# Order of weight-half splitting and pooling steps among the gate projections and attention in `mix`

A Trainium2 kernel in Tile, reviewed for correctness before it was run.

## The reference

~~~python
import jax, jax.numpy as jnp
from jax import lax
import numpy as np
D_MODEL = 1024
BATCH = 1
SEQ = 256
DEPTH = 2
POOL_WINDOWS = (2, 4, 8, 16)
POOL_WIDTH = 512
POOL_GROUP = POOL_WIDTH // len(POOL_WINDOWS)
N_HEADS = 8
HEAD_DIM = 64
ATTN_WIDTH = N_HEADS * HEAD_DIM
MOBA_BLOCK = 256
MOBA_TOP_K = 3
Q_CHUNK = 64
ROPE_THETA = 10000.0
N_BRANCH = 2
IN_WIDTH = POOL_WIDTH + 3 * ATTN_WIDTH + N_BRANCH * D_MODEL
D_FF = 2816
EPS = 1e-6
NEG = -1e30
kernel_name = "hybrid_pool_moba_macaron"
def rms_norm(x, g):
    xf = x.astype(jnp.float32)
    y = xf * lax.rsqrt(jnp.mean(xf * xf, axis=-1, keepdims=True) + EPS)
    return (y * g.astype(jnp.float32)).astype(x.dtype)
def swiglu(h, w_gate_up, w_down):
    a, b = jnp.split(h @ w_gate_up, 2, axis=-1)
    return (jax.nn.silu(a) * b) @ w_down
def rope(x):
    S, Dh = x.shape[1], x.shape[-1]
    half = Dh // 2
    inv_freq = 1.0 / (ROPE_THETA ** (jnp.arange(half, dtype=jnp.float32) * (2.0 / Dh)))
    ang = jnp.arange(S, dtype=jnp.float32)[:, None] * inv_freq[None, :]
    cos = jnp.cos(ang)[None, :, None, :]
    sin = jnp.sin(ang)[None, :, None, :]
    xf = x.astype(jnp.float32)
    x1, x2 = xf[..., :half], xf[..., half:]
    out = jnp.concatenate([x1 * cos - x2 * sin, x2 * cos + x1 * sin], axis=-1)
    return out.astype(x.dtype)
def multiscale_pool(u, w_grp, scale):
    B, S, _ = u.shape
    G = len(POOL_WINDOWS)
    uf = u.astype(jnp.float32).reshape(B, S, G, POOL_GROUP)
    csum = jnp.concatenate([jnp.zeros((B, 1, G, POOL_GROUP), jnp.float32),
                            jnp.cumsum(uf, axis=1)], axis=1)
    t = jnp.arange(S)
    means = []
    for g, w in enumerate(POOL_WINDOWS):
        lo = jnp.maximum(t + 1 - w, 0)
        cnt = (t + 1 - lo).astype(jnp.float32)
        means.append((csum[:, 1:, g] - csum[:, lo, g]) / cnt[None, :, None])
    pooled = jnp.stack(means, axis=2)
    d = (pooled - uf).astype(u.dtype)
    y = jnp.einsum('bsgc,gcd->bsgd', d, w_grp).reshape(B, S, POOL_WIDTH)
    return y * scale
def moba_attention(q, k, v):
    B, S, H, Dh = q.shape
    nb = -(-S // MOBA_BLOCK)
    pad = nb * MOBA_BLOCK - S
    kp = jnp.pad(k, ((0, 0), (0, pad), (0, 0), (0, 0)))
    vp = jnp.pad(v, ((0, 0), (0, pad), (0, 0), (0, 0)))
    kb = kp.reshape(B, nb, MOBA_BLOCK, H, Dh).transpose(0, 3, 1, 2, 4)
    vb = vp.reshape(B, nb, MOBA_BLOCK, H, Dh).transpose(0, 3, 1, 2, 4)
    kbar = jnp.mean(kb.astype(jnp.float32), axis=3)
    nc = S // Q_CHUNK
    qc = q.reshape(B, nc, Q_CHUNK, H, Dh).transpose(1, 0, 3, 2, 4)
    k_eff = min(MOBA_TOP_K, nb)
    scale = Dh ** -0.5
    bi = jnp.arange(B)[:, None, None, None]
    hi = jnp.arange(H)[None, :, None, None]
    blk_ids = jnp.arange(nb)
    def one_chunk(args):
        qi, ci = args
        q0 = ci * Q_CHUNK
        qblk = q0 // MOBA_BLOCK
        qpos = q0 + jnp.arange(Q_CHUNK)
        gate = jnp.einsum('bhqd,bhnd->bhqn', qi.astype(jnp.float32), kbar)
        gate = jnp.where(blk_ids < qblk, gate, NEG)
        _, sel = lax.top_k(gate, k_eff)
        valid = sel < qblk
        ksel = kb[bi, hi, sel]
        vsel = vb[bi, hi, sel]
        kown = lax.dynamic_index_in_dim(kb, qblk, axis=2, keepdims=False)
        vown = lax.dynamic_index_in_dim(vb, qblk, axis=2, keepdims=False)
        s_sel = jnp.einsum('bhqd,bhqknd->bhqkn', qi, ksel).astype(jnp.float32) * scale
        s_sel = jnp.where(valid[..., None], s_sel, NEG).reshape(B, H, Q_CHUNK, k_eff * MOBA_BLOCK)
        kpos = qblk * MOBA_BLOCK + jnp.arange(MOBA_BLOCK)
        s_own = jnp.einsum('bhqd,bhnd->bhqn', qi, kown).astype(jnp.float32) * scale
        s_own = jnp.where(kpos[None, :] <= qpos[:, None], s_own, NEG)
        p = jax.nn.softmax(jnp.concatenate([s_sel, s_own], axis=-1), axis=-1).astype(v.dtype)
        p_sel = p[..., :k_eff * MOBA_BLOCK].reshape(B, H, Q_CHUNK, k_eff, MOBA_BLOCK)
        p_own = p[..., k_eff * MOBA_BLOCK:]
        return (jnp.einsum('bhqkn,bhqknd->bhqd', p_sel, vsel)
                + jnp.einsum('bhqn,bhnd->bhqd', p_own, vown))
    out = lax.map(one_chunk, (qc, jnp.arange(nc)))
    return out.transpose(1, 0, 3, 2, 4).reshape(B, S, H * Dh)
def hybrid_layer(x, ffn1_norm, ffn1_w_gate_up, ffn1_w_down, mix_norm, w_in, b_gate,
                 pool_w, pool_scale, q_norm, k_norm, w_branch_pool, w_branch_attn, w_out,
                 ffn2_norm, ffn2_w_gate_up, ffn2_w_down):
    B, S, D = x.shape
    x = x + 0.5 * swiglu(rms_norm(x, ffn1_norm), ffn1_w_gate_up, ffn1_w_down)
    h = rms_norm(x, mix_norm)
    z = h @ w_in
    o1 = POOL_WIDTH
    o2 = o1 + ATTN_WIDTH
    o3 = o2 + ATTN_WIDTH
    o4 = o3 + ATTN_WIDTH
    u, q, k, v, gl = z[..., :o1], z[..., o1:o2], z[..., o2:o3], z[..., o3:o4], z[..., o4:]
    y_pool = multiscale_pool(u, pool_w, pool_scale)
    q = rope(rms_norm(q.reshape(B, S, N_HEADS, HEAD_DIM), q_norm))
    k = rope(rms_norm(k.reshape(B, S, N_HEADS, HEAD_DIM), k_norm))
    v = v.reshape(B, S, N_HEADS, HEAD_DIM)
    y_attn = moba_attention(q, k, v)
    gates = jax.nn.sigmoid(gl + b_gate).reshape(B, S, N_BRANCH, D)
    merged = gates[:, :, 0] * (y_pool @ w_branch_pool) + gates[:, :, 1] * (y_attn @ w_branch_attn)
    x = x + merged @ w_out
    x = x + 0.5 * swiglu(rms_norm(x, ffn2_norm), ffn2_w_gate_up, ffn2_w_down)
    return x
def setup_inputs(seed: int = 0) -> dict:
    key = jax.random.key(seed)
    ks = jax.random.split(key, 18)
    f32 = jnp.float32
    def w(k, shape, fan_in):
        return jax.random.normal(k, shape, f32) * (fan_in ** -0.5)
    def gain(k, shape):
        return 1.0 + 0.1 * jax.random.normal(k, shape, f32)
    L = DEPTH
    return {
        "x": jax.random.normal(ks[0], (BATCH, SEQ, D_MODEL), f32),
        "ffn1_norm": gain(ks[1], (L, D_MODEL)),
        "ffn1_w_gate_up": w(ks[2], (L, D_MODEL, 2 * D_FF), D_MODEL),
        "ffn1_w_down": w(ks[3], (L, D_FF, D_MODEL), D_FF),
        "mix_norm": gain(ks[4], (L, D_MODEL)),
        "w_in": w(ks[5], (L, D_MODEL, IN_WIDTH), D_MODEL),
        "b_gate": 0.1 * jax.random.normal(ks[6], (L, N_BRANCH * D_MODEL), f32),
        "pool_w": w(ks[7], (L, len(POOL_WINDOWS), POOL_GROUP, POOL_GROUP), POOL_GROUP),
        "pool_scale": gain(ks[8], (L, POOL_WIDTH)),
        "q_norm": gain(ks[9], (L, HEAD_DIM)),
        "k_norm": gain(ks[10], (L, HEAD_DIM)),
        "w_branch_pool": w(ks[11], (L, POOL_WIDTH, D_MODEL), POOL_WIDTH),
        "w_branch_attn": w(ks[12], (L, ATTN_WIDTH, D_MODEL), ATTN_WIDTH),
        "w_out": w(ks[13], (L, D_MODEL, D_MODEL), D_MODEL),
        "ffn2_norm": gain(ks[14], (L, D_MODEL)),
        "ffn2_w_gate_up": w(ks[15], (L, D_MODEL, 2 * D_FF), D_MODEL),
        "ffn2_w_down": w(ks[16], (L, D_FF, D_MODEL), D_FF),
    }
def reference(x, ffn1_norm, ffn1_w_gate_up, ffn1_w_down, mix_norm, w_in, b_gate,
              pool_w, pool_scale, q_norm, k_norm, w_branch_pool, w_branch_attn, w_out,
              ffn2_norm, ffn2_w_gate_up, ffn2_w_down):
    for l in range(DEPTH):
        x = hybrid_layer(x, ffn1_norm[l], ffn1_w_gate_up[l], ffn1_w_down[l], mix_norm[l],
                         w_in[l], b_gate[l], pool_w[l], pool_scale[l], q_norm[l], k_norm[l],
                         w_branch_pool[l], w_branch_attn[l], w_out[l],
                         ffn2_norm[l], ffn2_w_gate_up[l], ffn2_w_down[l])
    return x
_drawn_inputs = setup_inputs
def setup_inputs(seed=0):
    import zlib
    import numpy as np
    out = dict(_drawn_inputs(seed))
    spreads = {}
    factors = {'q_norm': 4.418, 'k_norm': 4.238}
    for name, (base, spread) in spreads.items():
        noise = np.random.default_rng([zlib.crc32(name.encode()), seed]).standard_normal(out[name].shape)
        drawn = base * np.exp(spread * noise) if base else spread * noise
        out[name] = __import__('jax').numpy.asarray(drawn.astype(out[name].dtype))
    for name, factor in factors.items():
        out[name] = (out[name] * factor).astype(out[name].dtype)
    return out
~~~

## The kernel before

This version gave wrong values:

~~~text
output 0 (1, 256, 1024): relative error 8.361e-01 (under 2e-2 is asked for); farthest at (0, 218, 827): -4.541262626647949 for 2.58205246925354
~~~

~~~python
from contextlib import ExitStack
import numpy as np
import concourse.bass as bass
import concourse.tile as tile
from concourse import mybir
from concourse._compat import with_exitstack
F32 = mybir.dt.float32
F32R = mybir.dt.float32r
AF = mybir.ActivationFunctionType
OP = mybir.AluOpType
AX = mybir.AxisListType
PSUM = bass.MemoryType.PSUM
P = 128
D = 1024
S = 256
L = 2
NK = D // P
DFF = 2816
NF = DFF // P
NH = 8
DH = 64
GW = 512
WINDOWS = (2, 4, 8, 16)
THETA = 10000.0
EPS = 1e-6
HALF = 8 * P
NEG = -1e30
BAND = P + 16
NU = L * (2 * (NF + NF // 2) + 24)
PAD = 16
PIECES = ((0, 1), (1, 2), (2, 3), (3, 4), (4, 6), (6, 8))
C_G1, C_GM, C_G2, C_BG, C_PS, NG = 0, 8, 16, 24, 40, 44
@with_exitstack
def trunk_kernel(ctx: ExitStack, tc: tile.TileContext, x_in, w_in, pw_in, qkn_in, rope_in, mask_in, band_in, out):
    nc = tc.nc
    ctx.enter_context(nc.allow_low_precision("float32r parts of exactly split float32 operands"))
    const = ctx.enter_context(tc.tile_pool(name="const", bufs=1))
    raws = ctx.enter_context(tc.tile_pool(name="raws", bufs=4))
    parts = ctx.enter_context(tc.tile_pool(name="parts", bufs=6))
    acts = ctx.enter_context(tc.tile_pool(name="acts", bufs=1))
    tmp = ctx.enter_context(tc.tile_pool(name="tmp", bufs=2))
    small = ctx.enter_context(tc.tile_pool(name="small", bufs=4))
    pmm = ctx.enter_context(tc.tile_pool(name="pmm", bufs=2, space=PSUM))
    four = ExitStack()
    def quarter(name):
        return pat.tile([P, 2, S], F32, name=name, tag="at")
    def half_psum(n):
        nonlocal pat
        four.close()
        pat = four.enter_context(tc.tile_pool(name="pat", bufs=n, space=PSUM))
    pat = None
    half_psum(4)
    ctx.push(four)
    act = nc.scalar.activation
    tt = nc.vector.tensor_tensor
    stt = nc.vector.scalar_tensor_tensor
    keep = tc.keep_in_program_order
    def mm(*args, **kw):
        return keep(nc.tensor.matmul(*args, **kw))
    def banks(pool, name):
        return pool.tile([P, 2, 2, S], F32, name=name, tag="mm" if pool is pmm else "at2")
    n_unit = [0]
    ahead = []
    def unit():
        if not ahead:
            request()
        return ahead.pop(0)
    def request(then=(), put=lambda i: i):
        if n_unit[0] == NU:
            return
        raw, hi, lo = buffers()
        u = n_unit[0]
        n_unit[0] += 1
        n = HALF if u < 4 else 2 * HALF
        for c in range(0, 2 * HALF, n):
            nc.sync.dma_start(raw[:, c:c + n], w_in[u, :, c:c + n])
        for h in range(2):
            split(raw[:, h * HALF:(h + 1) * HALF], hi[h], lo[h], put)
            for t, ps in then[h:h + 1]:
                drain(t, ps, put)
                for f in range(4 + 2 * h, 6 + 2 * h):
                    square_x(f, put)
        ahead.append((hi, lo))
    def buffers():
        raw = raws.tile([P, 2 * HALF], F32, name="raw", tag="raw")
        hi = [parts.tile([P, HALF], F32R, name="hi", tag="hi") for _ in range(2)]
        lo = [parts.tile([P, HALF], F32R, name="lo", tag="lo") for _ in range(2)]
        return raw, hi, lo
    def split(w, hi, lo, put=lambda i: i):
        put(act(hi, w, AF.Copy))
        put(tt(lo, w, hi.bitcast(F32), op=OP.subtract))
    def blk(z, b, n=1):
        c = b * P % HALF
        return z[b * P // HALF][:, c:c + n * P]
    def steps(z):
        if len(z.shape) == 3:
            z = z.rearrange("p a s -> p (a s)")
        return z.rearrange("p (s a c) -> p a s c", a=4, c=4)
    def prod(ps, w, xk, first, last):
        return mm(steps(ps), lhsT=w, rhs=steps(xk), start=first, stop=last)
    def chain(ps, hi, lo, b, xk, first, last):
        prod(ps, blk(hi, b), xk, first, False)
        return prod(ps[:, 0, :], blk(lo, b), xk[:, 0, :], False, last)
    def chain3(ps, hi, lo, b, xs, first=True, last=True):
        for i, xk in enumerate(xs):
            prod(ps, blk(hi, b + i), xk[:, 0, :], first and i == 0, False)
            prod(ps, blk(hi, b + i), xk[:, 1, :], False, False)
            prod(ps, blk(lo, b + i), xk[:, 0, :], False, last and i == len(xs) - 1)
    def columns(w, ps, ks):
        for k in ks:
            for j in range(2):
                chain(ps[j] if isinstance(ps, list) else ps[:, j], *w, 2 * k + j, hk[k], k == 0, k == NK - 1)
    def columns_high(w, ps, ks, single=False):
        hi, lo = w
        bs = [(k, j, ps[j] if isinstance(ps, list) else ps[:, j]) for k in ks for j in range(2)]
        for k, j, d in bs:
            if single:
                prod(d[:, 0, :], blk(hi, 2 * k + j), hk[k][:, 0, :], k == 0, False)
            else:
                prod(d, blk(hi, 2 * k + j), hk[k], k == 0, False)
        for k, j, d in bs:
            prod(d[:, 0, :], blk(lo, 2 * k + j), hk[k][:, 0, :], False, k == NK - 1)
        if single:
            for k, j, d in bs:
                prod(d[:, 1, :], blk(hi, 2 * k + j), hk[k][:, 1, :], False, False)
    def sum_pair(w, other=None, at=0, ps=None):
        ps = ps or banks(pmm, "ps")
        columns(w, ps, range(at))
        if other:
            other()
        columns(w, ps, range(at, NK))
        return ps
    def pair(w, t, other=None, at=0, ps=None):
        ps = sum_pair(w, other, at, ps)
        request()
        drain(t, ps)
    def drain(t, ps, put=lambda i: i):
        put(act(t, ps[:, :, 1, :], AF.Copy))
        put(tt(t, ps[:, :, 0, :], t, op=OP.add))
    def pairs(ws, ts):
        pss = [banks(pmm, "ps"), banks(pmm, "ps"), [quarter("pe") for _ in range(2)]]
        for a, b in PIECES:
            for w, ps in zip(ws, pss):
                columns_high(w, ps, range(a, b), a == 0 and w is ws[0])
        request(list(zip(ts[:2], pss)), keep)
        for j, pe in enumerate(pss[2]):
            keep(act(ts[2][:, j, :], pe[:, 1, :], AF.Copy))
            keep(tt(ts[2][:, j, :], pe[:, 0, :], ts[2][:, j, :], op=OP.add))
    def halves(d, v, put=lambda i: i):
        put(act(d[:, 0, :], v, AF.Copy))
        put(tt(d[:, 1, :], v, d[:, 0, :].bitcast(F32), op=OP.subtract))
    gx = acts.tile([P, L * NG + NK * S + 8], F32, name="gx")
    gain = gx[:, :L * NG].rearrange("p (l c) -> p l c", l=L)
    x = gx[:, L * NG:L * NG + NK * S].rearrange("p (k s) -> p k s", s=S)
    eps = const.tile([P, 1], F32, name="eps")
    qkn = const.tile([P, L, 2, 2 * DH], F32, name="qkn")
    ones = const.tile([P, P], F32, name="ones")
    nc.vector.memset(ones, 1.0)
    one_r = const.tile([P, P], F32R, name="one_r")
    keep(nc.scalar.dma_start(gx[:, :L * NG + S], x_in[:, :L * NG + S]))
    keep(nc.gpsimd.dma_start(gx[:, L * NG + S:L * NG + 2 * S], x_in[:, L * NG + S:L * NG + 2 * S]))
    w3 = [buffers() for _ in range(3)]
    keep(act(one_r, ones, AF.Copy))
    keep(nc.scalar.dma_start(w3[0][0][:, 4 * P:6 * P], w_in[0, :, 4 * P:6 * P]))
    busy = quarter("busy")[:, 0, :P]
    unit_c = nc.const_aps.tensor(1.0, [P, P], F32)
    for _ in range(8):
        mm(busy, lhsT=unit_c, rhs=unit_c, start=True, stop=True)
    nc.vector.memset(eps, EPS)
    ident = const.tile([P, P], F32, name="ident")
    keep(nc.gpsimd.memset(ident, 0.0))
    mask = const.tile([P, P], F32, name="mask")
    rope = const.tile([P, 2, 2, DH], F32, name="rope")
    NW = len(WINDOWS)
    uT = const.tile([P, NW, PAD + S], F32, name="uT")
    inv = const.tile([P, NW, PAD], F32, name="inv")
    for g, w in enumerate(WINDOWS):
        keep(nc.gpsimd.memset(inv[:, g, w - 1:], 1.0 / w))
        for t in range(w - 1):
            keep(nc.gpsimd.memset(inv[:, g, t:t + 1], 1.0 / (t + 1)))
    keep(nc.gpsimd.affine_select(out=ident, in_=ident, compare_op=OP.not_equal, fill=1.0, base=0,
                                 pattern=[[-1, P]], channel_multiplier=1))
    keep(nc.gpsimd.dma_start(gx[:, L * NG + 2 * S:L * NG + 4 * S], x_in[:, L * NG + 2 * S:L * NG + 4 * S]))
    for t in range(PAD):
        keep(nc.gpsimd.memset(uT[:, :, t:t + 1], 0.0))
    hx = acts.tile([P, NK, 2, S], F32R, name="hx")
    hk = [hx[:, k] for k in range(NK)]
    acc = acts.tile([P, S], F32, name="acc")
    def split_x(f, l, col, put=lambda i: i):
        g = gain[:, l, col + f:col + f + 1]
        put(act(hx[:, f, 0, :], x[:, f, :], AF.Copy, scale=g))
        put(stt(hx[:, f, 1, :], x[:, f, :], g, hx[:, f, 0, :].bitcast(F32), op0=OP.mult, op1=OP.subtract))
    def square_x(f, put=lambda i: i):
        if f == 0:
            put(act(acc, x[:, f, :], AF.Square))
        else:
            sq = small.tile([P, S], F32, name="sq", tag="sq", bufs=2)
            put(act(sq, x[:, f, :], AF.Square))
            put(tt(acc, acc, sq, op=OP.add))
    def prep(f, l, col, put=lambda i: i):
        split_x(f, l, col, put)
        square_x(f, put)
    def rsqrt(r, ss, inv):
        n = r.shape[-1]
        h = small.tile([P, n], F32, name="h", tag=f"nh{n}", bufs=1)
        nc.vector.tensor_scalar(h, ss, inv, EPS, op0=OP.mult, op1=OP.add)
        act(r, ss, AF.Abs_reciprocal_sqrt, scale=inv, bias=eps)
        a = small.tile([P, n], F32, name="a", tag=f"nt{n}", bufs=1)
        stt(a, r, -0.5, r, op0=OP.mult, op1=OP.mult)
        tt(a, a, h, op=OP.mult)
        stt(r, a, 1.5, r, op0=OP.add, op1=OP.mult)
    def by_token(r):
        dg = small.tile([P, 2, P], F32, name="dg", tag="sg", bufs=2)
        tt(dg, bc2(ident), r.rearrange("p (t s) -> p t s", t=2), op=OP.mult)
        rt = small.tile([P, 2], F32, name="rt", tag="rt", bufs=2)
        nc.vector.tensor_reduce(rt, dg, axis=AX.X, op=OP.add)
        return rt
    def factor_parts(put=lambda i: i):
        ar = small.tile([P, 2, S], F32R, name="ar", tag="dr", bufs=1)
        halves(ar, acc, put)
        return ar
    def factor_sums(ar):
        ss = quarter("ss")[:, 0]
        for j in range(2):
            prod(ss, one_r, ar[:, j, :], j == 0, j == 1)
        return ss
    def factor_end(ss, put=lambda i: i):
        r = small.tile([P, S], F32, name="r", tag="r", bufs=2)
        h, a = (small.tile([P, S], F32, name=n, tag="sq", bufs=2) for n in "ha")
        put(nc.vector.tensor_scalar(h, ss, 1.0 / D, EPS, op0=OP.mult, op1=OP.add))
        put(act(r, ss, AF.Abs_reciprocal_sqrt, scale=1.0 / D, bias=eps))
        put(stt(a, r, -0.5, r, op0=OP.mult, op1=OP.mult))
        put(tt(a, a, h, op=OP.mult))
        put(stt(r, a, 1.5, r, op0=OP.add, op1=OP.mult))
        return r
    def bc2(a):
        return a.unsqueeze(1).to_broadcast([P, 2, a.shape[-1]])
    def ffn(after, n0=0, end=False, more=None):
        gs = []
        for n, m in (("ga", 8), ("gc", 8), ("gb", NF - 16)):
            g = acts.tile([P, m, 2, S], F32R, name=n, tag=n)
            gs.extend(g[:, i] for i in range(m))
        abs_ = []
        hold = acts.tile([P, NK, 2, S], F32, name="hold", tag="gates")
        def wide():
            i = len(abs_)
            abs_.append((i, hold[:, i] if i < NK else tmp.tile([P, 2, S], F32, name="ab", tag="t512", bufs=5)))
            return abs_[-1][1]
        r = []
        if n0:
            pairs([unit() for _ in range(n0)], [wide() for _ in range(n0)])
            last = wide(), sum_pair(unit())
        else:
            ws = [unit() for _ in range(2)]
            ts = [wide() for _ in range(2)]
            pss = [banks(pmm, "ps") for _ in range(2)]
            for u, k0, k1 in ((0, 0, 6), (1, 0, 4), (0, 6, NK)) if more else ((0, 0, 7), (1, 0, 2), (0, 7, NK), (1, 2, 4)):
                columns(ws[u], pss[u], range(k0, k1))
            if more:
                ar = factor_parts(keep)
                drain(ts[0], pss[0], keep)
                more()
            else:
                drain(ts[0], pss[0])
                r.append(factor_end(factor_sums(factor_parts())))
            columns(ws[1], pss[1], range(4, NK))
            if more:
                r.append(factor_end(factor_sums(ar)))
            drain(ts[1], pss[1])
        def scale(j, put=lambda z: z):
            put(tt(abs_[j][1], abs_[j][1], bc2(r[0]), op=OP.mult))
        def gated(j):
            return abs_[j][1][:, 0, :], abs_[j][1][:, 1, :], small.tile([P, S], F32, name="sg", tag="sg", bufs=2)
        def finish(j):
            a, b, sg = gated(j)
            act(sg, a, AF.Silu)
            tt(sg, sg, b, op=OP.mult)
            halves(gs[j], sg)
        done = 0
        if n0:
            in_order(n0 + 1, last, wide, r, scale, gated, gs)
        for i in range(2, NF + 1) if not n0 else ():
            if i < NF:
                pair(unit(), wide())
            todo = range(done, min(done + 2, i) if i < NF else NF)
            done = todo.stop
            for j in todo:
                scale(j)
                finish(j)
        for b in range(NK * NF):
            f, k = divmod(b, NF)
            if b % 16 == 0:
                hi, lo = unit()
            if k == 0:
                ps = quarter("ps")
            if f < NK - 1 or not end:
                chain(ps, hi, lo, b % 16, gs[k], k == 0, k == NF - 1)
            elif k < NF - 5:
                chain(ps, hi, lo, b % 16, gs[k], k == 0, k == NF - 6)
            else:
                if k == NF - 5:
                    add_x(f, ps)
                    ps = quarter("ps")
                chain3(ps[:, 0, :], hi, lo, b % 16, gs[k:k + 1], k == NF - 5, k == NF - 1)
            if k == NF - 1:
                add_x(f, ps, f < NK - 1 or not end)
                after(f)
    def in_order(n, last, wide, r, scale, gated, gs):
        def opened():
            raw, hi, lo = buffers()
            nc.sync.dma_start(raw, w_in[n_unit[0]])
            n_unit[0] += 1
            keep(act(hi[0], raw[:, :HALF], AF.Copy))
            return raw, hi, lo
        def low(h):
            keep(tt(lo[h], raw[:, h * HALF:(h + 1) * HALF], hi[h].bitcast(F32), op=OP.subtract))
        def silu(js):
            zs = [gated(j) for j in js]
            for a, _, t in zs:
                keep(act(t, a, AF.Silu))
            return zs
        def times(zs):
            for _, b, t in zs:
                keep(tt(t, t, b, op=OP.mult))
        def parts_of(js, zs):
            for j, (_, _, t) in zip(js, zs):
                halves(gs[j], t, keep)
        request((), keep)
        ar = factor_parts(keep)
        ss = []
        js = new = range(0)
        nxt = None
        for i in range(n, NF):
            ps = sum_pair(unit(), (lambda: ss.append(factor_sums(ar))) if i == n else None, 2 if i == n else 0)
            raw, hi, lo = nxt or opened()
            drain(*last, keep)
            keep(act(hi[1], raw[:, HALF:], AF.Copy))
            low(0)
            low(1)
            ahead.append((hi, lo))
            last = wide(), ps
            if i == n:
                r.append(factor_end(ss[0], keep))
            zs = silu(js)
            nxt = opened()
            times(zs)
            new = range(js.stop, min(js.stop + 2, i))
            for j in new:
                scale(j, keep)
            parts_of(js, zs)
            js = new
        raw, hi, lo = nxt
        zs = silu(js)
        drain(*last, keep)
        keep(act(hi[1], raw[:, HALF:], AF.Copy))
        times(zs)
        low(0)
        for j in range(js.stop, NF):
            scale(j, keep)
        parts_of(js, zs)
        js = range(js.stop, NF)
        zs = silu(js)
        times(zs)
        parts_of(js, zs)
        low(1)
        ahead.append((hi, lo))
        request((), keep)
    def add_x(f, ps, two=True):
        t = x[:, f, :]
        if two:
            t = small.tile([P, S], F32, name="t", tag="sg", bufs=2)
            act(t, ps[:, 1, :], AF.Copy)
            stt(t, t, 0.5, x[:, f, :], op0=OP.mult, op1=OP.add)
        keep(stt(x[:, f, :], ps[:, 0, :], 0.5, t, op0=OP.mult, op1=OP.add))
    def tokens(mid=None):
        pt = pmm.tile([P, 2, GW], F32, name="pt", tag="mm")
        for kh in range(2):
            hi, lo = unit()
            for t in range(2):
                if kh and t and mid:
                    mid()
                ts = slice(t * P, (t + 1) * P)
                for kk in range(4):
                    k = kh * 4 + kk
                    wh, wl = blk(hi, 4 * kk, 4), blk(lo, 4 * kk, 4)
                    prod(pt[:, t], hx[:, k, 0, ts], wh, k == 0, False)
                    prod(pt[:, t, :S], hx[:, k, 0, ts], wl[:, :S], False, False)
                    prod(pt[:, t], hx[:, k, 1, ts], wh, False, False)
                    prod(pt[:, t, S:], hx[:, k, 0, ts], wl[:, S:], False, k == NK - 1)
        return pt
    def normed(pt, rt, name):
        z = acts.tile([P, 2, GW], F32, name=name, **({"tag": "v"} if name == "v" else {"tag": "tok", "bufs": 2}))
        for t in range(2):
            act(z[:, t, :], pt[:, t], AF.Copy, scale=rt[:, t:t + 1])
        return z
    def norm_rope(z, g, w, scaled):
        zh = z.rearrange("p t (h d) -> p t h d", d=DH)
        z3 = z.rearrange("p t (h d) -> p (t h) d", d=DH)
        wh = w.rearrange("p t (h d) -> p t h d", d=DH)
        ms = small.tile([P, 2 * NH], F32, name="ms", tag="ms", bufs=2)
        act(w, z, AF.Square)
        nc.vector.tensor_reduce(ms, w.rearrange("p t (h d) -> p (t h) d", d=DH), axis=AX.X, op=OP.add)
        ri = small.tile([P, 2 * NH], F32, name="ri", tag="ri", bufs=2)
        rsqrt(ri, ms, 1.0 / DH)
        ca = small.tile([P, 2, DH], F32, name="ca", tag="ca", bufs=2)
        cb = small.tile([P, 2, DH], F32, name="cb", tag="cb", bufs=2)
        keep(tt(ca, rope[:, 0, :, :], bc2(g[:, :DH]), op=OP.mult))
        keep(tt(cb, rope[:, 1, :, :], bc2(g[:, DH:]), op=OP.mult))
        h2 = DH // 2
        if scaled:
            tt(z3, z3, ri.unsqueeze(2).to_broadcast([P, 2 * NH, DH]), op=OP.mult)
        for o in range(2):
            tt(wh[:, :, :, o * h2:(o + 1) * h2], zh[:, :, :, (1 - o) * h2:(2 - o) * h2],
               cb[:, :, o * h2:(o + 1) * h2].unsqueeze(2).to_broadcast([P, 2, NH, h2]), op=OP.mult)
        tt(zh, zh, ca.unsqueeze(2).to_broadcast([P, 2, NH, DH]), op=OP.mult)
        tt(z, z, w, op=OP.add)
        if not scaled:
            nc.vector.tensor_scalar(ri, ri, DH ** -0.5, None, op0=OP.mult)
        return ri
    def to_features(z, zT):
        tp = banks(pat, "tp").rearrange("p t a (b c) -> p t (a b) c", c=P)
        for t in range(2):
            for p in range(NH // 2):
                keep(nc.tensor.transpose(tp[:, t, p, :], z[:, t, p * P:(p + 1) * P], ident))
        for t in range(2):
            act(zT[:, :, t * P:(t + 1) * P], tp[:, t], AF.Copy)
    def scores(qT, kT, p, sc, qs, ks):
        for h in range(2):
            hs = slice(h * DH, (h + 1) * DH)
            mm(sc[:, h], lhsT=qT[hs, p, qs], rhs=kT[hs, p, ks], start=True, stop=True)
    LOW, HIGH = slice(S, 3 * P), slice(0, S)
    def low_mask(low, pp):
        keep(tt(pp[:, :, :, LOW], low, mask.unsqueeze(1).unsqueeze(1).to_broadcast([P, 4, 2, P]), op=OP.add))
    def by_pair(z):
        return z.rearrange("p (a h) -> p a h", h=2)
    def largest(nb, i, at):
        for p in range(2):
            dg = at[:, :, p, P:]
            keep(tt(dg, dg, bc2(mask), op=OP.add))
        keep(nc.vector.tensor_reduce(by_pair(nb[:, 1, 4 * i:4 * i + 4]), at.rearrange("p h a s -> p a h s"),
                                     axis=AX.X, op=OP.max))
    def low_largest(nb, pp):
        keep(nc.vector.tensor_reduce(by_pair(nb[:, 0]), pp[:, :, :, LOW], axis=AX.X, op=OP.max))
    def shift(nb, i, rq):
        z = nb[:, :, 4 * i:4 * i + 4]
        keep(stt(z, z, -1.0, rq.rearrange("p (t h) -> p t h", t=2)[:, :, 4 * i:4 * i + 4], op0=OP.mult, op1=OP.mult))
    def exponentials(at, p, pr, rq, nb):
        rp = rq.rearrange("p (t h) -> p t h", t=2)
        su = small.tile([P, 2, 2], F32, name="su", tag="su")
        for h in range(2):
            n = 2 * p + h
            for t, c, z in ((0, LOW, pr[:, h, LOW]), (1, HIGH, at[:, h])):
                keep(act(pr[:, h, c], z, AF.Exp, scale=rp[:, t, n:n + 1], bias=nb[:, t, n:n + 1],
                         accum_out=su[:, t, h:h + 1]))
        return su
    def quotients(pr, su):
        keep(nc.vector.reciprocal(su, su))
        for t, c in enumerate((LOW, HIGH)):
            n = c.stop - c.start
            keep(tt(pr[:, :, c], pr[:, :, c], su[:, t, :].unsqueeze(2).to_broadcast([P, 2, n]), op=OP.mult))
    def by_key(z, pr, c):
        for h in range(2):
            keep(nc.tensor.transpose(z[:, h], pr[:, h, c * P:(c + 1) * P], ident))
    def values(pT, v, p, y):
        for i, t, c in ((0, 0, 2), (1, 0, 0), (1, 1, 1)):
            for s in range(2):
                h = 2 * p + s
                mm(y[s * DH:(s + 1) * DH, i], lhsT=v[:, t, h * DH:(h + 1) * DH],
                   rhs=pT[:, s, c * P:(c + 1) * P], start=t == 0, stop=t == i)
    def by_half(z):
        return z.rearrange("p (i c) -> p i c", c=P)
    def mix(l, after):
        ss = []
        pt = tokens(lambda: ss.append(factor_sums(factor_parts())))
        r = factor_end(ss[0])
        rt = by_token(r)
        half_psum(2)
        q = normed(pt, rt, "q")
        k = normed(tokens(), rt, "k")
        rows = acts.tile([P, 2, 2, GW], F32, name="rows", tag="gc")
        qk = acts.tile([P, 12, S], F32, name="qk", tag="gb")
        qT, kT, pw = qk[:, :4, :], qk[:, 4:8, :], qk[:, 8:10, :].rearrange("p a (b c) -> p (a b) c", c=P)
        nc.sync.dma_start(pw, pw_in[l])
        pwr = [tmp.tile([P, NW, P], F32R, name="pl", tag="t512", bufs=5) for _ in range(2)]
        act(pwr[0], pw, AF.Copy)
        tt(pwr[1], pw, pwr[0].bitcast(F32), op=OP.subtract)
        dd = []
        gates = acts.tile([P, NK, 2, S], F32, name="gates", tag="gates")
        hb = small.tile([P, NG - C_BG], F32, name="hb", tag="hb", bufs=1)
        keep(nc.vector.tensor_scalar(hb, gain[:, l, C_BG:], 0.5, None, op0=OP.mult))
        rh = small.tile([P, 2], F32, name="rh", tag="rh", bufs=1)
        nc.vector.tensor_scalar(rh, rt, 0.5, None, op0=OP.mult)
        def gate(f, other=None, at=0, ps=None):
            return sum_pair(unit(), other, at, ps)
        def end_gate(f, ps):
            drain(gates[:, f], ps, keep)
            keep(tt(gates[:, f], gates[:, f], bc2(r), op=OP.mult))
        def open_gate(f):
            for j in range(2):
                c = j * NK + f
                keep(act(gates[:, f, j, :], gates[:, f, j, :], AF.Tanh, scale=0.5, bias=hb[:, c:c + 1]))
        def project_u():
            us = [unit() for _ in range(2)]
            for g in range(0, NW, 2):
                ps = banks(pmm, "ps")
                for k in range(NK):
                    for j in range(2):
                        chain(ps[:, j], *us[k // 4], k % 4 * 4 + g + j, hk[k], k == 0, k == NK - 1)
                z = uT[:, g:g + 2, PAD:]
                drain(z, ps)
                tt(z, z, bc2(r), op=OP.mult)
        def pool_diff():
            room = gates.rearrange("p f a s -> p (f a s)")[:, 6 * S:]
            W = PAD + S
            sums = room[:, :NW * S].rearrange("p (g s) -> p g s", s=S)
            a = room[:, NW * S:NW * S + 3 * W].rearrange("p (g s) -> p g s", s=W)
            b = room[:, NW * S + 3 * W:NW * S + 5 * W].rearrange("p (g s) -> p g s", s=W)
            src, n = uT, NW
            for i, dst in enumerate((a, b, a, None)):
                h = 1 << i
                if n > 1:
                    lo = 2 * h - 1
                    dst = dst[:, :n - 1]
                    keep(tt(dst[:, :, lo:], src[:, 1:, lo:], src[:, 1:, lo - h:W - h], op=OP.add))
                keep(tt(sums[:, i, :], src[:, 0, PAD:], src[:, 0, PAD - h:W - h], op=OP.add))
                if n > 1:
                    src, n = dst, n - 1
                yield
            e = room[:, NW * S + 5 * W:][:, :NW * PAD].rearrange("p (g s) -> p g s", s=PAD)
            keep(tt(e, sums[:, :, :PAD], inv, op=OP.mult))
            keep(tt(e, e, uT[:, :, PAD:2 * PAD], op=OP.subtract))
            for g, w in enumerate(WINDOWS):
                z = uT[:, g, PAD:]
                keep(stt(z, sums[:, g, :], 1.0 / w, z, op0=OP.mult, op1=OP.subtract))
            keep(nc.vector.tensor_copy(uT[:, :, PAD:2 * PAD], e))
            yield
            for g in range(0, NW, 2):
                z = acts.tile([P, 2, 2, S], F32R, name="dd", tag="tok", bufs=2)
                halves(z.rearrange("p g a s -> p a g s"), uT[:, g:g + 2, PAD:], keep)
                dd.extend(z[:, j] for j in range(2))
                yield
        def pool_map(g, yp):
            for i, (w, h) in enumerate(((0, 0), (0, 1), (1, 0))):
                prod(yp, pwr[w][:, g, :], dd[g][:, h, :], i == 0, i == 2)
        def map_end(g, yp):
            sc = hb[:, C_PS - C_BG + g:C_PS - C_BG + g + 1]
            hi, lo = pk[g][:, 0, :], pk[g][:, 1, :]
            keep(act(hi, yp, AF.Copy, scale=sc))
            keep(stt(lo, yp, sc, hi.bitcast(F32), op0=OP.mult, op1=OP.subtract))
        def heads_end(p, y):
            keep(act(by_half(yk[p][:, 0, :]), y, AF.Copy))
            keep(tt(by_half(yk[p][:, 1, :]), y, by_half(yk[p][:, 0, :]).bitcast(F32), op=OP.subtract))
        rq = norm_rope(q, qkn[:, l, 0], rows[:, 0], False)
        v = normed(tokens(), rh, "v")
        norm_rope(k, qkn[:, l, 1], rows[:, 1], True)
        to_features(q, qT)
        project_u()
        pp = acts.tile([P, 4, 2, GW], F32, name="pp", tag="ga")
        yp = acts.tile([P, 8, 2, S], F32R, name="yp", tag="gc")
        yk, pk = ([yp[:, i] for i in range(a, a + 4)] for a in (0, 4))
        def flat():
            return banks(pat, "at").rearrange("p h a s -> p h (a s)")
        begun = []
        def next_half(low=True):
            if not begun:
                raw = raws.tile([P, 2 * HALF], F32, name="raw", tag="raw")
                nc.sync.dma_start(raw, w_in[n_unit[0]])
                n_unit[0] += 1
                begun.append((raw, [], []))
            raw, hi, lo = begun[0]
            h = len(hi)
            hi.append(parts.tile([P, HALF], F32R, name="hi", tag="hi"))
            keep(act(hi[h], raw[:, h * HALF:(h + 1) * HALF], AF.Copy))
            if low:
                half_low()
        def half_low():
            raw, hi, lo = begun[0]
            h = len(lo)
            lo.append(parts.tile([P, HALF], F32R, name="lo", tag="lo"))
            keep(tt(lo[h], raw[:, h * HALF:(h + 1) * HALF], hi[h].bitcast(F32), op=OP.subtract))
            if h:
                begun.clear()
                ahead.append((hi, lo))
        ats, two, low = [], [], []
        def by_block(z):
            return z.rearrange("p h a (b c) -> p (a b) h c", c=P)
        nb = small.tile([P, 2, 8], F32, name="nb", tag="nb")
        def score():
            low.append(banks(pmm, "low"))
            for p in range(4):
                scores(qT, kT, p, by_block(low[0])[:, p], slice(0, P), slice(0, P))
            for p in range(4):
                if p % 2 == 0:
                    two.append(flat().rearrange("p h (a s) -> p h a s", s=S))
                ats.append(two[-1][:, :, p % 2])
                scores(qT, kT, p, ats[p], slice(P, S), slice(0, S))
        def turn():
            low.append(banks(pmm, "low"))
            for p in range(4):
                by_key(by_block(low[1])[:, p], pp[:, p], 2)
            ats[:] = [z[:, :, p] for z in [flat().rearrange("p h (a s) -> p h a s", s=S) for _ in range(2)]
                      for p in range(2)]
            for p in range(4):
                for c in range(2):
                    by_key(ats[p][:, :, c * P:(c + 1) * P], pp[:, p], c)
        def finish():
            half_psum(4)
            ats[:] = [z[:, p, :] for z in [quarter("at") for _ in range(4)] for p in range(2)]
            for p in range(4):
                values(pp[:, p], v, p, by_half(ats[p]))
            for p in range(4):
                pool_map(p, ats[4 + p])
        def expo(p):
            return exponentials(ats[p], p, pp[:, p], rq, nb)
        to_features(k, kT)
        for _ in range(3):
            request()
        pool = pool_diff()
        ps = gate(0, score, NK // 2)
        for _ in range(2):
            next(pool)
        next_half()
        low_mask(by_block(low[0]), pp)
        largest(nb, 0, two[0])
        low_largest(nb, pp)
        shift(nb, 0, rq)
        next_half(False)
        end_gate(0, ps)
        half_low()
        ps = gate(1, ps=low[0])
        su = [expo(0)]
        largest(nb, 1, two[1])
        shift(nb, 1, rq)
        next_half(False)
        end_gate(1, ps)
        su.append(expo(1))
        open_gate(0)
        quotients(pp[:, 0], su[0])
        half_low()
        quotients(pp[:, 1], su[1])
        next_half()
        ps = gate(2)
        end_gate(2, ps)
        next_half()
        su.append(expo(2))
        quotients(pp[:, 2], su[2])
        next_half()
        ps = gate(3)
        end_gate(3, ps)
        su.append(expo(3))
        open_gate(1)
        quotients(pp[:, 3], su[3])
        open_gate(2)
        next(pool)
        next_half()
        ps = gate(4)
        end_gate(4, ps)
        next_half()
        open_gate(3)
        ps = gate(5, turn, NK // 4)
        keep(act(pp[:, :, :, LOW], by_block(low[1]), AF.Copy))
        next_half()
        open_gate(4)
        for p in range(4):
            keep(act(pp[:, p, :, HIGH], ats[p], AF.Copy))
        for _ in pool:
            pass
        end_gate(5, ps)
        next_half()
        open_gate(5)
        ps = gate(6, finish, NK // 2, low[1])
        for p in range(4):
            heads_end(p, by_half(ats[p]))
        for p in range(4):
            map_end(p, ats[4 + p])
        next_half()
        end_gate(6, ps)
        open_gate(6)
        next_half()
        last = sum_pair(unit())
        for _ in range(4):
            next_half()
        drain(gates[:, 7], last, keep)
        mt = acts.tile([P, NK, 2, S], F32R, name="mk", tag="ga")
        mk = [mt[:, i] for i in range(NK)]
        def mixed(f, ps):
            mg = tmp.tile([P, 2, S], F32, name="mg", tag="t512", bufs=5)
            for j in range(2):
                keep(act(mg[:, j, :], ps[j][:, 1, :], AF.Copy))
            for j in range(2):
                keep(tt(mg[:, j, :], ps[j][:, 0, :], mg[:, j, :], op=OP.add))
            keep(stt(mg, gates[:, f], 1.0, mg, op0=OP.add, op1=OP.mult))
            return mg
        ws, mgs = [], []
        for f in range(NK):
            if f % 2 == 0:
                ws.append(unit())
                ps = [quarter("two") for _ in range(2)]
            else:
                ps = banks(pmm, "two")
                ps = [ps[:, j] for j in range(2)]
            for j in range(2):
                for k in range(4):
                    chain(ps[j], *ws[f // 2], f % 2 * 8 + j * 4 + k, (pk, yk)[j][k], k == 0, k == 3)
            mgs.append(mixed(f, ps))
            if f:
                halves(mk[f - 1], mgs[f - 1][:, 0, :], keep)
            keep(tt(mgs[f][:, 0, :], mgs[f][:, 0, :], mgs[f][:, 1, :], op=OP.add))
            if f == 1:
                keep(tt(gates[:, 7], gates[:, 7], bc2(r), op=OP.mult))
            if f == 2:
                for j in range(2):
                    c = j * NK + 7
                    keep(act(gates[:, 7, j, :], gates[:, 7, j, :], AF.Tanh, scale=0.5, bias=hb[:, c:c + 1]))
            if f in (0, 1, 2, 5, 6, 7):
                next_half()
        halves(mk[-1], mgs[-1][:, 0, :], keep)
        for _ in range(2):
            next_half()
        ws, sums = [], []
        def project(f, k0=0, k1=NK):
            if f % 2 == k0 == 0:
                ws.append(unit())
            if k0 == 0:
                sums.append(quarter("ps"))
            ps = sums[f]
            for k in range(k0, k1):
                chain(ps, *ws[f // 2], f % 2 * 8 + k, mk[k], k == 0, k == NK - 1)
            if k1 == NK:
                t = small.tile([P, S], F32, name="t", tag="sg", bufs=2)
                keep(act(t, ps[:, 1, :], AF.Copy))
                keep(tt(x[:, f, :], ps[:, 0, :], x[:, f, :], op=OP.add))
                keep(tt(x[:, f, :], x[:, f, :], t, op=OP.add))
                if f in (0, 1, 2, 4, 5, 7):
                    next_half()
                after(f)
        for step in (*((f, 0, 5) for f in range(3)), *((f, 5, 7) for f in range(3)), *((f, 7) for f in range(3)), *((f,) for f in range(3, NK))):
            project(*step)
        next_half()
        return next_half
    for a, b in PIECES:
        if a > 3:
            c, d = L * NG + a * S, L * NG + b * S
            keep(nc.sync.dma_start(gx[:, c:d], x_in[:, c:d]))
        for u, (raw, hi, lo) in enumerate(w3):
            if (a, u) != (2, 0):
                keep(nc.sync.dma_start(raw[:, 2 * a * P:2 * b * P], w_in[u, :, 2 * a * P:2 * b * P]))
            if a == 0 and u == 0:
                keep(nc.vector.tensor_copy(hi[0][:, :2 * P], raw[:, :2 * P]))
                keep(act(hx[:, 0, 0, :], x[:, 0, :], AF.Copy, scale=gain[:, 0, C_G1:C_G1 + 1]))
                keep(tt(lo[0][:, :2 * P], raw[:, :2 * P], hi[0][:, :2 * P].bitcast(F32), op=OP.subtract))
                keep(stt(hx[:, 0, 1, :], x[:, 0, :], gain[:, 0, C_G1:C_G1 + 1], hx[:, 0, 0, :].bitcast(F32),
                         op0=OP.mult, op1=OP.subtract))
                continue
            if u == 0:
                for f in range(a, b):
                    split_x(f, 0, C_G1, keep)
            split(raw[:, 2 * a * P:2 * b * P], blk(hi, 2 * a, 2 * (b - a)), blk(lo, 2 * a, 2 * (b - a)), keep)
        for f in {4: (0, 1), 6: (2, 3)}.get(a, ()):
            square_x(f, keep)
    n_unit[0] = 3
    ahead.extend(w[1:] for w in w3)
    runs = {2: (0, 3), 4: (3, 5), 6: (5, 7), 7: (7, 8)}
    def store(f):
        if f in runs:
            a, b = runs[f]
            nc.sync.dma_start(out[:, a:b, :], x[:, a:b, :])
    for l in range(L):
        ffn(lambda f: prep(f, l, C_GM), 3 if l == 0 else 0)
        if l == 0:
            for d, z in ((rope, rope_in), (mask, mask_in), (qkn, qkn_in)):
                keep(nc.sync.dma_start(d, z))
        more = mix(l, lambda f: prep(f, l, C_G2, keep))
        if l + 1 < L:
            ffn(lambda f: prep(f, l + 1, C_G1), more=more)
        else:
            ffn(store, end=True, more=more)
def _feat(a):
    return a.reshape(-1, P).T
def _blocks(w, m):
    return w.reshape(w.shape[0] // P, P, -1, m).transpose(2, 1, 0, 3)
def _ffn_units(gu, dn):
    a, b = _blocks(gu[:, :DFF], P), _blocks(gu[:, DFF:], P)
    up = np.stack([a, b], axis=3).reshape(NF, P, 16 * P)
    d = _blocks(dn, P).transpose(1, 0, 2, 3).reshape(P, -1, 16 * P).transpose(1, 0, 2)
    return [up, d]
def _weights(i, l):
    w = i["w_in"][l]
    units = _ffn_units(i["ffn1_w_gate_up"][l], i["ffn1_w_down"][l])
    for c in (1, 2, 3, 0):
        z = _blocks(w[:, c * GW:(c + 1) * GW], GW)[0]
        units.append(z.reshape(P, 2, 16 * P).transpose(1, 0, 2))
    g = _blocks(w[:, 4 * GW:], P).reshape(2, NK, P, NK * P)
    units.append(g.reshape(2, NK, P, NK, P).transpose(1, 2, 3, 0, 4).reshape(NK, P, 16 * P))
    br = np.stack([_blocks(i["w_branch_pool"][l], P), _blocks(i["w_branch_attn"][l], P)], axis=2)
    for z in (br, _blocks(i["w_out"][l], P)):
        units.append(z.reshape(4, 2, P, 8 * P).transpose(0, 2, 1, 3).reshape(4, P, 16 * P))
    return units + _ffn_units(i["ffn2_w_gate_up"][l], i["ffn2_w_down"][l])
def _gains(i, l):
    return np.concatenate(
        [_feat(i[n][l]) for n in ("ffn1_norm", "mix_norm", "ffn2_norm", "b_gate", "pool_scale")], axis=1)
def _head_gains(i, l):
    g = [np.concatenate([i[n][l], i[n][l][DH // 2:], i[n][l][:DH // 2]]) for n in ("q_norm", "k_norm")]
    return np.tile(np.stack(g)[None], (P, 1, 1))
def _rope():
    half = DH // 2
    inv = (1.0 / (np.float32(THETA) ** (np.arange(half, dtype=np.float32) * np.float32(2.0 / DH)))).astype(np.float32)
    ang = np.arange(S, dtype=np.float32)[:, None] * inv[None, :]
    c, s = np.cos(ang), np.sin(ang)
    t = np.stack([np.concatenate([c, c], 1), np.concatenate([-s, s], 1)])
    return t.reshape(2, 2, P, DH).transpose(2, 0, 1, 3).astype(np.float32)
def _band():
    ti, to = np.arange(S)[:, None], np.arange(S)[None, :]
    o = np.zeros((P, len(WINDOWS), BAND + P), np.float32)
    for g, w in enumerate(WINDOWS):
        m = ((ti <= to) & (ti > to - w)) / np.minimum(to + 1, w) - (ti == to)
        o[:, g, :BAND] = m[:P, :BAND]
        o[:, g, BAND:] = m[P:, P:]
    return o
def kernel(**inputs):
    import concourse.bacc as _bacc
    from concourse.bass_utils import run_bass_kernel_spmd as _run
    i = {n: np.asarray(a) for n, a in inputs.items()}
    arrays = {
        "x": np.concatenate(
            [_gains(i, l) for l in range(L)] + [i["x"][0].T.reshape(NK, P, S).transpose(1, 0, 2).reshape(P, -1)], axis=1),
        "w": np.concatenate([u for l in range(L) for u in _weights(i, l)], axis=0),
        "pw": i["pool_w"].transpose(0, 2, 1, 3),
        "qkn": np.stack([_head_gains(i, l) for l in range(L)], axis=1),
        "rope": _rope(),
        "mask": np.where(np.arange(P)[None, :] <= np.arange(P)[:, None], 0.0, NEG).astype(np.float32),
        "band": _band(),
    }
    nc = _bacc.Bacc("TRN2", target_bir_lowering=False, num_devices=1)
    args = []
    for n in arrays:
        arrays[n] = np.ascontiguousarray(arrays[n])
        args.append(nc.dram_tensor(n, arrays[n].shape, mybir.dt.from_np(arrays[n].dtype), kind="ExternalInput").ap())
    args.append(nc.dram_tensor("out_0_dram", (P, NK, S), F32, kind="ExternalOutput").ap())
    with tile.TileContext(nc) as tc:
        trunk_kernel(tc, *args)
    r = _run(nc, [arrays], core_ids=[0])
    o = r.results[0]["out_0_dram"]
    return np.ascontiguousarray(o.transpose(1, 0, 2).reshape(D, S).T)[None]
~~~

## The change

The change re-times vector and scalar work inside `mix` so that the tensor engine waits less between the gate projections. Around gate 0 the subtraction that forms the first low weight part moves behind the score mask and maxima, so the first exponentials can start sooner. Around gates 4 and 5 two pooling steps run earlier, the remaining pooling steps move ahead of the copies of the transposed probabilities, and the next weight half moves behind them. The arithmetic and the number of weight units stay the same.

~~~diff
--- before.py
+++ after.py
@@ -618,16 +618,17 @@
         pool = pool_diff()
         ps = gate(0, score, NK // 2)
         for _ in range(2):
             next(pool)
-        next_half()
+        next_half(False)
         low_mask(by_block(low[0]), pp)
         largest(nb, 0, two[0])
         low_largest(nb, pp)
         shift(nb, 0, rq)
         next_half(False)
         end_gate(0, ps)
-        half_low()
+        for _ in range(2):
+            half_low()
         ps = gate(1, ps=low[0])
         su = [expo(0)]
         largest(nb, 1, two[1])
         shift(nb, 1, rq)
@@ -654,18 +655,21 @@
         next(pool)
         next_half()
         ps = gate(4)
         end_gate(4, ps)
-        next_half()
+        next_half(False)
         open_gate(3)
+        for _ in range(2):
+            next(pool)
+        half_low()
         ps = gate(5, turn, NK // 4)
         keep(act(pp[:, :, :, LOW], by_block(low[1]), AF.Copy))
-        next_half()
         open_gate(4)
+        for _ in pool:
+            pass
         for p in range(4):
             keep(act(pp[:, p, :, HIGH], ats[p], AF.Copy))
-        for _ in pool:
-            pass
+        next_half()
         end_gate(5, ps)
         next_half()
         open_gate(5)
         ps = gate(6, finish, NK // 2, low[1])
~~~

## The check

The check is the build for the chip, then a run in the instruction-level simulator with its race detector on. The run must end, and the outputs must be finite and agree with the reference within bounds. The ways it can end:

A. it passes
B. a data race: two accesses to the same memory (SBUF, PSUM or DRAM) that nothing orders, a PSUM bank conflict among them
C. a semaphore race: a wait that different increments can meet, or an increment or clear that is not ordered with a wait and can change what the wait sees
D. deadlock or hang: instructions wait on each other for ever, whether the build finds the cycle, the simulator stops, or the run times out
E. NaN or inf turns up in an output or on the way
F. wrong values: finite, but they differ from the reference by more than the check allows
G. a read of memory that was never written or still holds another tile's data, or an access out of bounds
H. the build refuses the kernel: no space, an operand or instruction that the hardware rules do not allow, or a check of the builder such as low-precision accumulation
I. the chip stops the program with an error

## The review, before the run

**Weight halves.** The first `next_half(False)` opens a raw tile and `hi[0]`, and the second adds `hi[1]`. The two `half_low()` calls then make `lo[0]` and `lo[1]`, clear `begun` and append to `ahead`.

After three `request()` calls and `gate(0)`, two units are ahead, and this pair makes three before `gate(1)` pops. Around gate 4, `next_half()` has already made `lo[0]`. The new `next_half(False)` plus `half_low()` therefore completes that unit before `gate(5)`. The next unit is still split by two `next_half()` calls before `gate(6)`. Unit order and count are unchanged.

**Slots and deadlock.** `parts` holds six `hi` and six `lo`, which is three units. The early `hi[0]` takes gate 0's first half, free after k = 0..3. `hi[1]` waits for gate 0's last matmuls, as it did before. Neither `score` nor gate 0 needs those tiles, so no cycle forms. The four `raw` slots suffice, since a raw is held only slightly longer.

**PSUM.** `gate(1, ps=low[0])` writes after `low_mask` has read that tile, in tracked program order. Each `ps[:, j]` is 512 fp32, one bank, so the k = 0 start covers one bank only. The HIGH copies still precede `finish`, which closes and reopens `pat`. The `dd` tiles reuse the `tok` slots of `q` and `k`, whose transposes are done, and they are complete before `pool_map` reads them. These places are safe.

**Shared storage of pooling and gates.** This place deserves the least trust. `pool_diff` takes its scratch from `gates.rearrange("p f a s -> p (f a s)")[:, 6 * S:]`. One gate occupies 2·S = 512 floats, so the scratch begins at 1536, which is exactly `gates[:, 3]`.

| Scratch | Flat range | Gate storage |
|---|---|---|
| `sums[0]`, `sums[1]` | 1536..2047 | gate 3 |
| `sums[2]`, `sums[3]` | 2048..2559 | gate 4 |
| `a`, `b`, `e` | 2560..3983 | gates 5 to 7 |

Only gates 0 to 2 may be drained while pooling is live. The generator yields after i = 0, 1, 2, 3, once after the `e`/`uT` step, and twice for `dd`. The new code runs it in this order:

1. Two `next(pool)` after `gate(0)` write `sums[0]` and `sums[1]`.
2. `end_gate(3, ps)` drains into `gates[:, 3]` and overwrites both.
3. One `next(pool)` writes `sums[2]` into `gates[:, 4, 0]`.
4. `end_gate(4, ps)` overwrites `sums[2]`.
5. `open_gate(3)` puts tanh values where `sums[0]` and `sums[1]` were.
6. Two `next(pool)` write `sums[3]` over the finished logits in `gates[:, 4, 1]`, then consume all four sums in `stt(z, sums[:, g, :], 1.0 / w, z, ...)`.
7. `open_gate(4)` takes tanh of a 16-token sum of u as the attention gate of feature block 4.

Three of the four pooling groups therefore use gate data instead of window sums. The attention gate for features 512..639 is wrong as well. This happens in both layers.

The overlap lies inside one tile, so dependency tracking orders the conflicting accesses in program order. It reports no race, and every byte read has been written. The values stay finite.

The earlier version has the same collision: `end_gate(3)` and `end_gate(4)` also ran before pooling finished. That is enough to explain its 0.836 error. The change brings steps i = 3 and `e` forward only to after `end_gate(4)`. To be sound, the sums must be consumed before `end_gate(3)`, or live in other storage. `end_gate(5)` comes after the generator is exhausted, so `a`, `b` and `e` are not hit.

**Numerics elsewhere.** The exact hi/lo splits, the softmax shift and the masks are untouched. The error is of order one and cannot fit under 2e-2.

Chances: A 3%, B 1%, C 0.5%, D 2%, E 0.5%, F 91%, G 1%, H 0.5%, I 0.5%.

Forecast: F.

## The result

The version gave wrong values.

~~~text
output 0 (1, 256, 1024): relative error 4.444e-01 (under 2e-2 is asked for); farthest at (0, 63, 345): 3.200746774673462 for -0.9087188839912415
~~~

## The repair

A later version passed the same check. Against the failing version:

~~~diff
--- before.py
+++ after.py
@@ -510,7 +510,7 @@
                 drain(z, ps)
                 tt(z, z, bc2(r), op=OP.mult)
         def pool_diff():
-            room = gates.rearrange("p f a s -> p (f a s)")[:, 6 * S:]
+            room = acts.tile([P, 8 * 2 * S], F32, name="room", tag="gc")
             W = PAD + S
             sums = room[:, :NW * S].rearrange("p (g s) -> p g s", s=S)
             a = room[:, NW * S:NW * S + 3 * W].rearrange("p (g s) -> p g s", s=W)
@@ -556,8 +556,6 @@
         to_features(q, qT)
         project_u()
         pp = acts.tile([P, 4, 2, GW], F32, name="pp", tag="ga")
-        yp = acts.tile([P, 8, 2, S], F32R, name="yp", tag="gc")
-        yk, pk = ([yp[:, i] for i in range(a, a + 4)] for a in (0, 4))
         def flat():
             return banks(pat, "at").rearrange("p h a s -> p h (a s)")
         begun = []
@@ -653,15 +651,16 @@
         quotients(pp[:, 3], su[3])
         open_gate(2)
         next(pool)
-        next_half()
+        next_half(False)
         ps = gate(4)
         end_gate(4, ps)
+        half_low()
         next_half(False)
         open_gate(3)
         for _ in range(2):
             next(pool)
         half_low()
-        ps = gate(5, turn, NK // 4)
+        ps = gate(5, turn, NK // 2)
         keep(act(pp[:, :, :, LOW], by_block(low[1]), AF.Copy))
         open_gate(4)
         for _ in pool:
@@ -670,19 +669,23 @@
             keep(act(pp[:, p, :, HIGH], ats[p], AF.Copy))
         next_half()
         end_gate(5, ps)
+        for _ in range(2):
+            next_half()
+        open_gate(5)
+        yp = acts.tile([P, 8, 2, S], F32R, name="yp", tag="gc")
+        yk, pk = ([yp[:, i] for i in range(a, a + 4)] for a in (0, 4))
+        ps = gate(6, finish, NK // 2, low[1])
         next_half()
-        open_gate(5)
-        ps = gate(6, finish, NK // 2, low[1])
         for p in range(4):
             heads_end(p, by_half(ats[p]))
         for p in range(4):
             map_end(p, ats[4 + p])
         next_half()
         end_gate(6, ps)
+        next_half()
         open_gate(6)
-        next_half()
         last = sum_pair(unit())
-        for _ in range(4):
+        for _ in range(2):
             next_half()
         drain(gates[:, 7], last, keep)
         mt = acts.tile([P, NK, 2, S], F32R, name="mk", tag="ga")
~~~

## Which parts matter

Each of these was run through the same check:

- only the part of the repair at lines 513 to 513 (from `room = gates.rearrange("p f a s -> p (f a s)")[:, 6 * S:]`) of the failing version: passed the check
- only the part of the repair at lines 656 to 659 (from `next_half()`) of the failing version: gave wrong values, as before
- only the part of the repair at lines 664 to 664 (from `ps = gate(5, turn, NK // 4)`) of the failing version: gave wrong values, as before
- only the part of the repair at lines 673 to 675 (from `next_half()`) of the failing version: gave wrong values, as before
- only the part of the repair at lines 682 to 685 (from `open_gate(6)`) of the failing version: gave wrong values, as before

## Why

**The fault.** The pooling scratch and the gate results occupy the same floats of one tile while both are live:

`room = gates.rearrange("p f a s -> p (f a s)")[:, 6 * S:]`

`gates` is `[P, NK, 2, S]`, so one gate takes 2·256 = 512 floats per partition and `room` starts at float 1536, the first float of `gates[:, 3]`. `sums` is the first `NW * S` = 1024 floats of `room`. So `sums[0]` and `sums[1]` cover 1536..2047, both halves of gate 3. `sums[2]` covers 2048..2303, which is `gates[:, 4, 0]`, and `sums[3]` covers 2304..2559, which is `gates[:, 4, 1]`.

The failing version runs these steps in code order:

1. Two `next(pool)` after gate 0 write `sums[0]` and `sums[1]`.
2. `end_gate(3, ps)` drains gate 3 over both.
3. `next(pool)` writes `sums[2]`.
4. `end_gate(4, ps)` overwrites it with gate 4 logits.
5. `open_gate(3)` turns the floats of `sums[0]` and `sums[1]` into tanh values.
6. The first of the two `next(pool)` writes `sums[3]` over the attention logits of gate 4. The second reads all four sums in `stt(z, sums[:, g, :], 1.0 / w, z, ...)` and in the `e` step.
7. `open_gate(4)` takes the tanh of a 16-token sum where the logits stood.

Pooling groups 0, 1 and 2 are therefore built from gate data, and the attention gate of features 512..639 is built from `sums[3]`. `mix` runs in both layers, so this happens twice. All the values are finite, and the accesses lie in one tile and keep program order. That agrees with the tool reporting wrong values (0.4444) and no race.

**The change did not introduce it.** The version before it has the same `room` line and also failed, at 0.8361. There, `open_gate(4)` came before the step that writes `sums[3]`, so a raw sum replaced a finished gate. In the failing version the sum at least passes through tanh. This fits the smaller error, but no run isolates it.

**The cure.** `room = acts.tile([P, 8 * 2 * S], F32, name="room", tag="gc")` gives the scratch its own tile, apart from `gates`. That line alone passed the check. It removes the overlap instead of hiding it, because no gate drain can reach the sums any more.

In code order, `room` is first written after the last use of `rows`, and its last read comes before `heads_end` first writes `yp`. One `gc` slot therefore serves the three tiles in turn. `room` is as large as `yp`, 4096 floats, so the tag does not grow.

**The rest of the repair.** Four other parts were run alone and each still gave wrong values: the one around gate 4's `next_half`, the changed `at` of `gate(5, turn, NK // 4)`, the one at lines 673 to 675, and the one at lines 682 to 685. They change when work is issued. The line-513 run passed without the other edits, so moving the `yp` allocation is not needed. That move alone was not run.

**Not settled.** No run divides the 0.4444 between the pooled groups, the spoilt gate and the two layers. The farthest element, feature 345, does not point to a block, since `w_out` and the second FFN mix features.

## On a chip

It would do the same harm on a chip, with wrong numbers and no error: the overwrites follow from offsets in one tile and from program order, and do not depend on how the simulator works. This rests on the code; no chip run is shown.

## The review in hindsight

The review was right in both letter and cause. The deciding step was turning the slice offset into floats ("One gate occupies 2·S = 512 floats, so the scratch begins at 1536, which is exactly `gates[:, 3]`") and then placing each `next(pool)` against each `end_gate`. Of the two cures it names, letting the sums "live in other storage" is what the one-line repair does.

One true sentence leaves out a difference: "The earlier version has the same collision". The storage and the early drains are the same, but the outcome there differs. In that version `for _ in pool` ran after `open_gate(4)`, so a raw sum overwrote a gate that was already open. In the reviewed version the sum goes through tanh. That the collision "is enough to explain its 0.836 error" is plausible, but no run of that version with the scratch moved is shown.

## What to carry to other kernels

When scratch is carved out of a result tile by a flattened slice, write down the flat range of every piece and the first and last use of each, then set them against every write and read of the result, since the scratch can also spoil the result. Do this again whenever generator steps or drains are moved. Overlap inside one tile in program order need not show as a race: here it came out as finite wrong values, and a separate tile for the scratch removed it.
